# A change to a kernel

A Trainium2 kernel in raw Bass. Each change is traced through the code before it is run; then its result is given, and at the end why.

## The inputs

From the reference program:

~~~python
D_MODEL = 1024
BATCH = 1
SEQ = 512
DEPTH = 2
DEC_BATCH = 1
DEC_SEQ = 32
PAST_LEN = 256
CHUNK = 64
Q_BLOCK = 128
H_A = 4
D_A = D_MODEL // 16
DV_A = 2 * D_A
ATT_WIDTH = H_A * DV_A
H_M = 4
D_M = D_MODEL // 16
ML_WIDTH = H_M * D_M
CONV_CH = D_MODEL // 4
CONV_K = 3
MIX_WIDTH = ATT_WIDTH + ML_WIDTH + CONV_CH
H_X = 4
D_X = D_MODEL // H_X
N_MEM = 256
D_FF = -(-8 * D_MODEL // (3 * 256)) * 256
NUM_BUCKETS = 32
MAX_DISTANCE = 128
EPS = 1e-6
IN_WIDTHS = (H_A * 2 * D_A, H_A * 2 * D_A, H_A * DV_A, ML_WIDTH, ML_WIDTH, ML_WIDTH, ML_WIDTH, H_M, H_M, CONV_CH, CONV_CH, CONV_CH)
IN_COLS = sum(IN_WIDTHS)
kernel_name = 'hybrid_streaming_encoder_step'
~~~

The reference program's inputs, by name, type and shape:

~~~text
x_prompt: float32 [1, 512, 1024]
x_sample: float32 [1, 32, 1024]
mem_prompt: float32 [1, 256, 1024]
cache_att_k: float32 [2, 1, 256, 4, 128]
cache_att_v: float32 [2, 1, 256, 4, 128]
cache_mem_k: float32 [2, 1, 256, 4, 256]
cache_mem_v: float32 [2, 1, 256, 4, 256]
state_mlstm_C: float32 [2, 1, 4, 64, 64]
state_mlstm_n: float32 [2, 1, 4, 64]
state_mlstm_m: float32 [2, 1, 4]
state_conv: float32 [2, 1, 2, 256]
norm_mix: float32 [2, 1024]
w_in: float32 [2, 1024, 3336]
mlstm_gate_bias: float32 [2, 2, 4]
conv_w: float32 [2, 3, 256]
lambda_params: float32 [2, 4, 64]
norm_att_heads: float32 [2, 512]
norm_mlstm_heads: float32 [2, 256]
w_out: float32 [2, 1024, 1024]
norm_cross: float32 [2, 1024]
w_cq: float32 [2, 1024, 1024]
w_ck: float32 [2, 1024, 1024]
w_cv: float32 [2, 1024, 1024]
w_co: float32 [2, 1024, 1024]
norm_ffn: float32 [2, 1024]
w_gate: float32 [2, 1024, 2816]
w_up: float32 [2, 1024, 2816]
w_down: float32 [2, 2816, 1024]
rel_bias: float32 [32, 4]
norm_final: float32 [1024]
~~~

## The kernel

This version passes the check below. Parts that the changes do not touch are left out, as marked.

~~~python
import math
from contextlib import ExitStack
import concourse.bass as bass
import numpy as np
from concourse import mybir
F32 = mybir.dt.float32
F32R = mybir.dt.float32r
I32 = mybir.dt.int32
ALU = mybir.AluOpType
ACT = mybir.ActivationFunctionType
AX = mybir.AxisListType
P = 128
D = 1024
KT = D // P
SEQ, DEC, PAST, N_MEM = 512, 32, 256, 256
DEPTH = 2
T = SEQ + DEC
HALF = T // 2
HALVES = ((0, HALF), (HALF, T))
H_A, D_A, DV_A = 4, 64, 128
H_M, D_M, L_M = 4, 64, 64
NC_M = SEQ // L_M + 1
TM = NC_M * L_M
HC = H_M * NC_M
H_X, D_X = 4, 256
D_FF = 2816
FT = D_FF // P
FFH = FT // 2
EPS = 1e-6
MASKED = -1e30
BIAS_SCALE = 8.0
NQ = SEQ // P
OFF = {}
# ... lines 34 to 36 left out
    OFF[_n] = _at
    _at += _w
ML_FILL = [("qa", 1), ("ka", 1)]
ATT_FILL = [("va", 1), ("ck", 0), ("cv", 0), ("qa", 2), ("ka", 2), ("va", 2), ("qa", 3), ("ka", 3), ("va", 3),
            ("ck", 1), ("cv", 1), ("ck", 2), ("cv", 2), ("ck", 3), ("cv", 3), ("ck", 4), ("ck", 5)]
CROSS_FILL = [[("cq", 2), ("cq", 3), ("cv", 4), ("cv", 5)], [("cq", 4), ("cq", 5), ("ck", 6), ("ck", 7)],
              [("cq", 6), ("cq", 7), ("cv", 6), ("cv", 7)], []]
FINISHED = (4, 5, 0, 1, 2, 3)
KORD = (0, 1, 4, 5, 6, 7, 2, 3)
C_ID, C_ANTI, C_BLK, C_MASK, C_SEL, C_CHUNK, C_HOT = 0, 128, 256, 384, 448, 704, 713
C_ALL = C_HOT + 640
RAW, LA = 3, 1
NHL = LA + 1
# ... lines 50 to 70 left out
def build_units():
    units, tiles, steps = [], [], []
    def tile(kind, j):
        if kind in ("ml", "gates", "o", "b", "c", "h", "qa", "ka", "va"):
            name, jj = (("mq", "mk", "mv")[j // 2], j % 2) if kind == "ml" else (kind, j)
            parts, m = [("w_in", 0, KT, OFF[name] + P * jj, 0)], 8 if kind == "gates" else P
        elif kind in ("down0", "down1"):
            f = int(kind[-1])
            parts, m = [("w_down", f * FFH, 6, P * j, 0), ("w_down", f * FFH + 6, FFH - 6, P * j, 6)], P
        else:
            parts, m = [("w_" + kind, 0, KT, P * j, 0)], P
        out = []
        for n, (w, r0, nk, c0, k0) in enumerate(parts):
            units.append(dict(w=w, r0=r0, nk=nk, c0=c0, m=m, k0=k0, tile=len(tiles), slot=len(tiles) % 2,
                              first=n == 0, last=n == len(parts) - 1, kind=kind, j=j))
            cut = [0, nk] if kind in ("ck", "cv", "down0", "down1") else [0, KT - 1, KT] if (kind, j) in (("out", 0), ("out", 1)) else \
                [0, 2, 5, KT] if (kind, j) in (("gates", 0), ("cq", 0), ("gate", 0)) else [0, nk // 2, nk]
            out += [("unit", (len(units) - 1, a, b)) for a, b in zip(cut, cut[1:])]
        tiles.append((kind, j, len(units) - 1))
        return out
    def weave(phases, fill):
        items = []
        for f in fill:
            items += [(f, 0)] if f[0] in ("ck", "cv") else [(f, 0), (f, 1)]
        made, done = {}, 0
        for n, (before, behind) in enumerate(phases):
            steps.extend(before)
            upto = round((n + 1) * len(items) / len(phases))
            for f, half in items[done:upto]:
                if half == 0:
                    made[f] = tile(*f)
                steps.append(made[f][half])
                if f[0] == "ck" and f[1] % 2:
                    steps.append(("mk_turn", f[1] // 2))
            done = upto
            steps.extend(behind)
    steps.append(("pads", 0))
    gates = tile("gates", 0)
    steps.extend([gates[0], ("norm_sum", 0), gates[1], ("norm", 0), gates[2]])
    between = {0: [("params", 0)], 1: [("rows_scan", 0)], 2: [("rows_last", 0)], 3: [("rows_carry", 0)],
               4: [("rows_turn", 0)], 5: [("lam", 0)]}
    for n in range(6):
        steps.extend(tile("ml", n))
        steps.extend(between[n])
    for n in range(2):
        steps.extend(tile("o", n))
    ml = []
    for b in range(3):
        ml += [([(step, b)], []) for step in ("ml_score", "ml_turn", "ml_state", "ml_floor", "ml_out")]
    ml[-1][1].append(("a_turn", 0))
    weave(ml, [("c", 0), ("h", 0), ("b", 0), ("c", 1), ("h", 1), ("b", 1), ("qa", 0), ("ka", 0), ("va", 0)] + ML_FILL)
    jobs = [(h, i) for h in range(H_A) for i in range(NQ + 1)]
    phases = []
    finish = {0: [("f_square", 4)], 1: [("f_sum", 4)], 2: [("f_scale", 4), ("f_square", 5)], 3: [("f_sum", 5)], 4: [("f_scale", 5)]}
    for n in range(len(jobs) + 3):
        ph, behind = [], []
# ... lines 127 to 144 left out
        phases[(NQ + 1) * (H_A - 1) + n][0].append(("f_split", k))
    weave(phases[:-1], ATT_FILL)
    steps.extend(phases[-1][0])
    o0, o1 = tile("out", 0), tile("out", 1)
    steps.extend([o0[0], ("f_sum", H_A - 1), ("f_scale", H_A - 1), o1[0], ("f_split", KORD[-1]), o0[1], o1[1], ("stat", ("out", 0))])
    def residual(kind, m0=0):
        for m in range(m0, KT):
            steps.extend(tile(kind, m))
            if m and kind != "down0":
                steps.append(("stat", (kind, m - 1)))
        if kind != "down0":
            steps.append(("stat", (kind, KT - 1)))
    residual("out", 2)
    q0 = tile("cq", 0)
    steps.extend([q0[0], ("norm_sum", 1), q0[1], ("norm", 1), q0[2]])
    jobs = [(h, i) for h in range(H_X) for i in range(NQ + 1)]
    phases = []
    for n in range(len(jobs) + 3):
        ph = []
        if 2 <= n < len(jobs) + 2:
            ph.append(("x_prob", jobs[n - 2]))
        if n >= 3 and jobs[n - 3][1] == NQ:
            ph += [("x_mix", (jobs[n - 3][0], 0)), ("x_mix", (jobs[n - 3][0], 1))]
        if 1 <= n <= len(jobs):
            ph.append(("x_soft", jobs[n - 1]))
        if n < len(jobs):
            if jobs[n][1] == 0:
                ph.append(("x_keys", jobs[n][0]))
            ph.append(("x_score", jobs[n]))
        phases.append((ph, []))
    steps.extend(tile("cq", 1))
    at = 0
    for h in range(H_X):
        n = (NQ + 1) if h < H_X - 1 else len(phases) - at
        weave(phases[at:at + n], CROSS_FILL[h])
        at += n
    residual("co")
    g0 = tile("gate", 0)
    steps.extend([g0[0], ("norm_sum", 2), g0[1], ("norm", 2), g0[2]])
    for f in range(2):
# ... lines 185 to 187 left out
            steps.extend(tile("up", f * FFH + m))
        residual(f"down{f}")
    return units, tiles, steps
def banks_of(kind, j):
    banks = {"params": (0,), "norm_sum": (2,), "norm": (2, 3), "rows_last": (1,), "rows_carry": (2,), "rows_turn": (0,),
             "ml_score": (0, 1, 2, 3), "ml_turn": (0, 1, 2, 3), "ml_state": (0, 1, 2, 3), "ml_floor": (0,),
             "ml_out": (0, 1, 2, 3), "a_turn": (0, 1, 2, 3), "a_score": (0, 1), "a_prob": (2,), "a_mix": (3,),
             "mk_turn": (3,), "f_sum": (2,), "f_scale": (2, 3), "x_keys": (3,), "x_prob": (2,), "x_mix": (2, 3)}
    if kind == "x_score":
        return (job(j) % 2,)
    return banks.get(kind, ())
def job(j):
    return (NQ + 1) * j[0] + j[1]
class Plan:
    def __init__(self):
        self.units, self.tiles, self.steps = build_units()
        self.tile_of = {(k, j): (n, u) for n, (k, j, u) in enumerate(self.tiles)}
        self.slot_freed, freed = [], [0, 0]
        for n, (kind, _, _) in enumerate(self.tiles):
# ... lines 207 to 210 left out
        for kind, j in self.steps:
# ... lines 212 to 215 left out
PLAN = Plan()
SUMS = [step for step in PLAN.steps if step[0] in ("norm_sum", "f_sum")]
INS = ["x_prompt", "x_sample", "mem_prompt", "cache_att_k", "cache_att_v", "cache_mem_k", "cache_mem_v",
# ... lines 219 to 221 left out
OUTS = [("y_prompt", (1, SEQ, D)), ("y_sample", (1, DEC, D)),
# ... lines 223 to 229 left out
EVEN_ODD = ((0, D_M), (D_M, P))
def ml_blocks(b):
    return [(b, c) for c in range(NC_M - 1)] if b < 2 else [(0, NC_M - 1), (1, NC_M - 1)]
def att_shape(i):
    return (P, P * i, P * (i + 1)) if i < NQ else (DEC, SEQ, PAST + DEC)
def hybrid_streaming_encoder_step(nc, dram, out):
    ctx = ExitStack()
    with ctx:
        ctx.enter_context(nc.allow_non_contiguous_dma(reason="a few short rows of parameters and states"))
        def sb(name, shape, dt=F32):
            return ctx.enter_context(nc.sbuf_tensor(name, shape, dt))
        def sem(name):
            return ctx.enter_context(nc.semaphore(name))
# ... lines 243 to 245 left out
        raw = sb("raw", [P, RAW, KT, P])
        w_hi = sb("w_hi", [P, NHL, KT, P], F32R)
        w_lo = sb("w_lo", [P, NHL, KT, P], F32R)
# ... lines 249 to 287 left out
        def region(name, shape, dt=F32, at=None):
            words = int(np.prod(shape[1:]))
            if at is None:
                at = top[0]
                top[0] += (words + 7) // 8 * 8
            assert at + words <= size, (name, at + words, size)
            return nc.alloc_sbuf_tensor_at(name, shape, dt, offset=base + 4 * at)
        FW = FFH * T
        mkT = region("mkT", [P, KT, N_MEM])
        mv = region("mv", [P, 2, D])
# ... lines 298 to 366 left out
        def bank(name):
            return ctx.enter_context(nc.psum_tensor(name, [P, 512], F32))
        proj = [[bank(f"proj{s}{h}") for h in range(2)] for s in range(2)]
        wk = [bank(f"work{b}") for b in range(4)]
        raw_in = [sem(f"raw_in{r}") for r in range(RAW)]
        split_hi, split_lo = sem("split_hi"), sem("split_lo")
        unit_done = sem("unit_done")
        slot_free = [sem(f"slot_free{s}") for s in range(2)]
# ... lines 375 to 394 left out
        k_stored, mk_stored, mv_stored = sem("k_stored"), sem("mk_stored"), sem("mv_stored")
# ... lines 396 to 398 left out
        sems = [*raw_in, split_hi, split_lo, unit_done, *slot_free, *full, *free, params_in, bias_in, rows_spread, root_ready, xn_hi_s, xn_lo_s, xg_hi_s, xg_lo_s, sq_ready, sq_added, head_sq, pads_set,
                o_sig, biased, ls_in, ls_out, scan_done, carry_done, gate_in, gate_exp, diag_done, conv_done, lam_sums,
                lam_exp, lam_done, ml_exp, ml_dec, ml_h, *past_in, a_neg, a_exp, a_ready, *xmem_in, x_negd, x_exp, x_ready,
                xo_hi_s, hid_in, g_act_s, hid_hi_s, hid_lo_s, k_stored, mk_stored, mv_stored, *v_stored, stored, own_dve,
                own_act]
        units, tiles, steps = PLAN.units, PLAN.tiles, PLAN.steps
        def mixers_stored(e):
            e.wait_ge(stored, 16 * 10)
            e.wait_ge(k_stored, 32 * H_A)
            for r in range(2):
                e.wait_ge(v_stored[r], 32 * (H_A // 2))
        def head_tile(k):
            return att_o[:, k, :] if k < H_A else mq[:, k - H_A, 0:T] if k < 6 else oc[:, k - 6, :]
        def next_operand(name):
            return {"out": (g_cross, xg_hi, xg_lo), "co": (g_ffn, xg_hi, xg_lo), "down1": (g_next, xn_hi, xn_lo)}[name]
        def stat_at(j):
            return KT * ("out", "co", "down1").index(j[0]) + j[1]
        def splits_next(n, a, b):
            return b == units[n]["nk"] if (units[n]["kind"], units[n]["j"]) == ("out", 1) else a == 0
        def memory_stored(e):
            e.wait_ge(mk_stored, 16 * H_X)
            e.wait_ge(mv_stored, 16)
        def token_sums(pe, bank, x, columns):
            n = columns.shape[-1]
            for t in range(NQ):
                nc.tensor.matmul(bank[:, n * t:n * t + n], x[:, P * t:P * t + P], columns, start=True, stop=True)
            return nc.tensor.matmul(bank[0:DEC, n * NQ:n * NQ + n], x[:, SEQ:T], columns, start=True, stop=True)
        def inverse_root(v, settle, n):
            x, w, r = ms[:, 0:n], ms_work[:, 0:n], root[:, 0:n]
            settle(v.tensor_scalar(w.bitcast(I32), x.bitcast(I32), 1, None, ALU.logical_shift_right))
            settle(v.tensor_scalar(r.bitcast(I32), w.bitcast(I32), -1, 0x5F3759DF, ALU.mult, ALU.add))
            for step in range(3):
                settle(v.tensor_tensor(w, x, r, ALU.mult))
                settle(v.scalar_tensor_tensor(out=w, in0=w, scalar=-0.5, in1=r, op0=ALU.mult, op1=ALU.mult))
                last = v.scalar_tensor_tensor(out=r, in0=w, scalar=1.5, in1=r, op0=ALU.add, op1=ALU.mult)
                if step < 2:
                    settle(last)
            return last
        def tile_full(e, kind, j):
            e.wait_ge(unit_done, PLAN.tile_of[kind, j][1] + 1)
        def tile_read(e, kind, j):
            n = PLAN.tile_of[kind, j][0]
            e.wait_ge(slot_free[n % 2], PLAN.slot_freed[n])
        def bank_full(e, kind, j, b):
            e.wait_ge(full[b], PLAN.fills[kind, j, b])
        def bank_read(e, kind, j, b):
            e.wait_ge(free[b], PLAN.fills[kind, j, b])
        def banks_free(e, kind, j):
            for b in banks_of(kind, j):
                if PLAN.filled_before[kind, j][b]:
                    e.wait_ge(free[b], PLAN.filled_before[kind, j][b])
# ... lines 450 to 452 left out
        with nc.Block() as block:
# ... lines 454 to 514 left out
            def _(dve):
# ... lines 516 to 542 left out
                for k in range(KT):
                    dve.wait_ge(p_mh, k + 1)
                    nc.vector.tensor_tensor(mem_lo[:, k, :], proj[k % 2][1][:, 0:N_MEM], mem_hi[:, k, :].bitcast(F32), ALU.subtract).then_inc(p_ml, 1)
                for h in range(H_A):
                    dve.wait_ge(p_bm, h + 1)
                    nc.vector.tensor_scalar(bias8[:, h, :], proj[h % 2][0][:], BIAS_SCALE, None, ALU.mult).then_inc(p_bc, 1)
                dve.wait_ge(p_bc, H_A)
                nc.vector.memset(bias8[0:64, :, SEQ - 64:SEQ], MASKED)
        nc.all_engine_barrier()
        with nc.Fori(0, DEPTH) as L:
            with nc.Block() as block:
                @block.sync
                def _(sp):
                    def load(dst, src, s):
                        sp.dma_start(dst, src).then_inc(s, 16)
                    def weights(n):
                        if n < len(units):
                            u, r = units[n], n % RAW
                            if n >= RAW:
                                sp.wait_ge(split_lo, n - RAW + 1)
                            w = of(u["w"]).rearrange("l (k p) n -> p (l k) n", p=P)
                            load(raw[:, r, 0:u["nk"], 0:u["m"]], w[:, u["r0"]:u["r0"] + u["nk"], u["c0"]:u["c0"] + u["m"]], raw_in[r])
                    def of(name):
                        return dram[name][bass.ds(L, 1)]
                    def to(name):
                        return out[name][bass.ds(L, 1)]
                    def load_past(h):
                        r = h % 2
                        load(past_k[:, r], of("cache_att_k").rearrange("l b (t p) h d -> p (l b t) h d", p=P)[:, :, h, :], past_in[r])
                        load(past_v[:, r], of("cache_att_v").rearrange("l b (t p) h d -> p (l b t) h d", p=P)[:, :, h, :], past_in[r])
                    def load_memory(h):
                        r = h % 2
                        load(xk_raw[:, r], of("cache_mem_k").rearrange("l b (t p) h d -> p (l b t) h d", p=P)[:, :, h, :], xmem_in[r])
                        load(xv[:, r], of("cache_mem_v").rearrange("l b (t p) h d -> p (l b t) h d", p=P)[:, :, h, :], xmem_in[r])
# ... lines 577 to 594 left out
                    for kind, j in steps:
                        if kind == "unit":
# ... lines 597 to 600 left out
                                    weights(RAW + k)
                            if a == 0:
                                weights(n + LA + RAW)
                            if b < u["nk"]:
                                continue
                            if u["kind"] == "out" and u["j"] == 0:
                                sp.wait_ge(xn_lo_s, KT)
# ... lines 608 to 619 left out
                                    load(to("p_conv").rearrange("l b j (k p) -> p (l b j) k", p=P)[:, :, k], u_out[:, k, 0, :], stored)
                                    load(to("s_conv").rearrange("l b j (k p) -> p (l b j) k", p=P)[:, :, k], u_out[:, k, 1, :], stored)
                                n_stored += 4
                            if u["kind"] == "cv" and u["j"] == KT - 1:
                                tile_read(sp, "cv", KT - 1)
                                tile_read(sp, "cv", KT - 2)
                                load(to("p_mem_v").rearrange("l b (t p) h d -> p (l b t) (h d)", p=P), mv[:], mv_stored)
                        elif kind == "rows_turn":
                            sp.wait_ge(carry_done, 1)
# ... lines 629 to 664 left out
                def _(pe):
                    mm, tp = nc.tensor.matmul, nc.tensor.transpose
                    def operand(u, k):
# ... lines 668 to 675 left out
                        if kind in ("cq", "gate", "up"):
                            if (kind, u["j"]) in (("cq", 0), ("gate", 0)):
                                pe.wait_ge(xg_lo_s, (0 if kind == "cq" else KT) + kk + 1)
                            return xg_hi[:, kk, :], xg_lo[:, kk, :]
                        if kind in ("down0", "down1"):
                            if u["j"] == 0:
                                pe.wait_ge(hid_lo_s, u["r0"] - u["k0"] + kk + 1)
                            return hid_hi[:, kk, :], hid_lo[:, kk, :]
                        if (kind, u["j"]) == ("out", 0):
                            pe.wait_ge(xn_lo_s, KORD.index(kk) + 1)
                        return xn_hi[:, kk, :], xn_lo[:, kk, :]
                    def project(n, k_from, k_to):
                        u = units[n]
                        kind, t = u["kind"], u["tile"]
                        if k_from == 0:
                            pe.wait_ge(split_lo, n + 1)
                            if u["first"] and t >= 2:
                                pe.wait_ge(slot_free[t % 2], PLAN.slot_freed[t - 2])
                        for n_k in range(k_from, k_to):
                            k = KORD[n_k] if kind == "out" else n_k
                            xh, xl = operand(u, k)
                            wh, wl = w_hi[:, n % NHL, k, :], w_lo[:, n % NHL, k, :]
                            first, final = u["first"] and n_k == 0, u["last"] and n_k == u["nk"] - 1
                            pb = proj[u["slot"]]
                            if kind == "cv":
                                for tt in range(2):
                                    o, c = pb[tt][:, 0:P], slice(P * tt, P * tt + P)
                                    mm(o, xl[:, c], wh, start=first, stop=False)
                                    mm(o, xh[:, c], wl, start=False, stop=False)
                                    last = mm(o, xh[:, c], wh, start=False, stop=final)
# ... lines 706 to 761 left out
                            def spread(bank, q, more):
                                if j < 2:
                                    return mm(bank[:, 0:w], const[0:HC, C_SEL + P * j:C_SEL + P * j + P],
                                              diag[:, q, 0:8, :], start=True, stop=not more)
                                for n in range(2):
                                    last = mm(bank[:, L_M * n:L_M * n + L_M], const[0:HC, C_SEL + P * n:C_SEL + P * n + P],
                                              diag[:, q, 8, :], start=True, stop=not more)
                                    if more:
                                        last = mm(bank[:, L_M * n:L_M * n + L_M], ident, const[:, C_MASK:C_MASK + L_M],
                                                  start=False, stop=True)
                                return last
# ... lines 773 to 778 left out
                                    tile_read(pe, "ml", n)
# ... lines 780 to 827 left out
                            tile_read(pe, "va", h)
                            tile_read(pe, "ka", h)
                            tile_read(pe, "qa", h)
# ... lines 831 to 877 left out
                            tile_read(pe, "ck", 2 * j)
                            tile_read(pe, "ck", 2 * j + 1)
# ... lines 880 to 897 left out
                            tile_read(pe, "cq", 2 * h)
                            tile_read(pe, "cq", 2 * h + 1)
# ... lines 900 to 923 left out
                def _(act):
                    af = nc.scalar.activation
                    own = [0]
                    def settle(ins):
                        own[0] += 1
                        ins.then_inc(own_act, 1)
                        act.wait_ge(own_act, own[0])
                    def split(n):
                        if n < len(units):
                            act.wait_ge(raw_in[n % RAW], 16 * (n // RAW + 1))
                            if n >= NHL:
                                act.wait_ge(unit_done, n - NHL + 1)
                            u = units[n]
                            if u["kind"] == "gates":
                                src = raw[:, n % RAW, :, 0:8].rearrange("p k (q h) -> p k q h", q=2)
                                dst = w_hi[:, n % NHL, :, 0:64].rearrange("p k (q h) -> p k q h", q=2)[:, :, :, 0:H_M]
                                for q in range(2):
                                    last = af(dst[:, :, q, :], src[:, :, q, :], ACT.Copy)
                                last.then_inc(split_hi, 1)
                            else:
                                af(w_hi[:, n % NHL, 0:u["nk"], :], raw[:, n % RAW, 0:u["nk"], :], ACT.Copy).then_inc(split_hi, 1)
                    def evacuate(n):
                        u = units[n]
                        kind, j = u["kind"], u["j"]
                        if not u["last"]:
                            return
                        if kind == "ck":
                            act.wait_ge(unit_done, n + 1)
                            af(mkT[:, j, :], proj[u["slot"]][0][:, 0:N_MEM], ACT.Copy).then_inc(slot_free[u["slot"]], 1)
                        elif kind == "cv":
                            act.wait_ge(unit_done, n + 1)
                            for tt in range(2):
                                af(mv[:, tt, P * j:P * j + P], proj[u["slot"]][tt][:, 0:P], ACT.Copy).then_inc(slot_free[u["slot"]], 1)
                        elif (kind, j) == ("o", 1):
                            tile_read(act, "o", 0)
                            tile_read(act, "o", 1)
                            af(mo[:], mo[:], ACT.Sigmoid).then_inc(o_sig, 1)
                        elif kind == "gate":
                            if j == 0:
                                memory_stored(act)
                            tile_read(act, "gate", j)
                            af(g_act[:, j % 2, :], g_act[:, j % 2, :], ACT.Silu).then_inc(g_act_s, 1)
                        elif kind == "up":
                            act.wait_ge(hid_in, j + 1)
                            af(hid_hi[:, j % FFH, :], hid[:, j % 2, :], ACT.Copy).then_inc(hid_hi_s, 1)
                    for n in range(LA):
                        split(n)
                    for kind, j in steps:
                        if kind == "unit":
                            n, a, b = j
                            if splits_next(n, a, b):
                                split(n + LA)
                            if b == units[n]["nk"]:
                                evacuate(n)
                        elif kind == "norm":
                            bank_full(act, kind, j, 2)
                            af(rstd[:, SEQ:T], wk[2][:, 0:DEC], ACT.Copy).then_inc(free[2], 1)
                            bank_full(act, kind, j, 3)
                            af(rstd[:, 0:SEQ], wk[3][:], ACT.Copy).then_inc(free[3], 1)
                        elif kind == "stat":
                            (name, k), g, hi, q = j, *next_operand(j[0])[:2], stat_at(j)
# ... lines 985 to 990 left out
                            else:
                                if k >= 3 or q >= KT:
                                    act.wait_ge(sq_added, (KT - 1) * (q // KT) + max(k - 2, 0))
                                af(sq[:, k % 2, :], xT[:, k, :], ACT.Square).then_inc(sq_ready, 1)
                            af(hi[:, k, :], xT[:, k, :], ACT.Copy, scale=g[:, k:k + 1]).then_inc(xg_hi_s, 1)
                        elif kind == "rows_scan":
                            act.wait_ge(ls_in, 1)
# ... lines 998 to 1068 left out
                                tile_full(act, "va", H_A - 1)
# ... lines 1070 to 1082 left out
                        elif kind == "x_prob":
# ... lines 1084 to 1086 left out
                            if h >= 2:
                                bank_full(act, "x_mix", (h - 2, 1), 2)
                            af(pT[:, h % 2, :, q0:q0 + m], wk[2][:, 0:2 * m].rearrange("p (t m) -> p t m", t=2), ACT.Copy).then_inc(free[2], 1)
                        elif kind == "x_mix":
                            k = 2 * j[0] + j[1]
                            if k == 0:
                                tile_full(act, "out", KT - 1)
                            bank_full(act, kind, j, 3)
                            af(xn_hi[:, k, 0:SEQ], wk[3][:, 0:SEQ], ACT.Copy).then_inc(xo_hi_s, 1)
                            bank_full(act, kind, j, 2)
                            af(xn_hi[:, k, SEQ:T], wk[2][:, 0:DEC], ACT.Copy).then_inc(xo_hi_s, 1)
                @block.vector
                def _(dve):
                    v = nc.vector
                    own = [0]
                    def settle(ins):
                        own[0] += 1
                        ins.then_inc(own_dve, 1)
                        dve.wait_ge(own_dve, own[0])
                    def split(n):
                        if n < len(units):
                            dve.wait_ge(split_hi, n + 1)
                            u, r, s = units[n], n % RAW, n % NHL
                            if u["kind"] == "gates":
                                for q in range(2):
                                    dst = slice(32 * q, 32 * q + H_M)
                                    last = v.tensor_tensor(w_lo[:, s, :, dst], raw[:, r, :, H_M * q:H_M * q + H_M],
                                                           w_hi[:, s, :, dst].bitcast(F32), ALU.subtract)
                                last.then_inc(split_lo, 1)
                            else:
                                v.tensor_tensor(w_lo[:, s, 0:u["nk"], :], raw[:, r, 0:u["nk"], :],
                                                w_hi[:, s, 0:u["nk"], :].bitcast(F32), ALU.subtract).then_inc(split_lo, 1)
                    def evacuate(n):
                        u = units[n]
                        kind, j, s = u["kind"], u["j"], u["slot"]
                        if not u["last"] or kind in ("ck", "cv"):
                            return
                        def scaled(dst, by=1.0, rows=slice(0, P)):
                            for h, (a, b) in enumerate(HALVES):
                                src = proj[s][h][rows, 0:HALF]
                                if by == 1.0:
                                    last = v.tensor_tensor(dst[:, a:b], src, rstd[rows, a:b], ALU.mult)
                                else:
                                    last = v.scalar_tensor_tensor(out=dst[:, a:b], in0=src, scalar=by, in1=rstd[rows, a:b],
                                                                  op0=ALU.mult, op1=ALU.mult)
                                last.then_inc(slot_free[s], 1)
                            return last
                        dve.wait_ge(unit_done, n + 1)
                        if kind == "gates":
                            for h, (a, b) in enumerate(HALVES):
                                v.tensor_tensor(gst[:, 0, a:b], proj[s][h][0:H_M, 0:HALF], rstd[0:H_M, a:b], ALU.mult)
                                v.tensor_tensor(gst[:, 1, a:b], proj[s][h][32:32 + H_M, 0:HALF], rstd[32:32 + H_M, a:b],
                                                ALU.mult).then_inc(slot_free[s], 1)
                            tile_read(dve, "gates", 0)
                            dve.wait_ge(bias_in, 16)
# ... lines 1142 to 1180 left out
                        elif kind == "b":
                            v.tensor_tensor(oc[:, j, 0:HALF], ybuf[:, 0:HALF], proj[s][0][:, 0:HALF], ALU.mult).then_inc(slot_free[s], 1)
                            k = SEQ - HALF
                            v.tensor_tensor(oc[:, j, HALF:SEQ], ybuf[:, HALF:SEQ], proj[s][1][:, 0:k], ALU.mult)
                            v.tensor_tensor(oc[:, j, SEQ:T], ybuf[:, SEQ + 2:T + 2], proj[s][1][:, k:HALF], ALU.mult).then_inc(slot_free[s], 1)
                            v.tensor_copy(u_out[:, j, 1, :], ubuf[:, T + 2:T + 4]).then_inc(conv_done, 1)
                        elif kind in ("out", "co", "down0", "down1"):
                            for h, (a, b) in enumerate(HALVES):
                                v.tensor_tensor(xT[:, j, a:b], xT[:, j, a:b], proj[s][h][:, 0:HALF], ALU.add).then_inc(slot_free[s], 1)
                        elif kind == "gate":
                            if j == 0:
                                memory_stored(dve)
                            scaled(g_act[:, j % 2, :])
                        elif kind == "up":
                            scaled(hid[:, j % 2, :])
                            tile_read(dve, "up", j)
                            dve.wait_ge(g_act_s, j + 1)
                            v.tensor_tensor(hid[:, j % 2, :], hid[:, j % 2, :], g_act[:, j % 2, :], ALU.mult).then_inc(hid_in, 1)
                            dve.wait_ge(hid_hi_s, j + 1)
                            v.tensor_tensor(hid_lo[:, j % FFH, :], hid[:, j % 2, :], hid_hi[:, j % FFH, :].bitcast(F32), ALU.subtract).then_inc(hid_lo_s, 1)
                    def roots(kind, j, width, heads):
                        n = (NQ + 1) * heads
                        m = n - heads
                        v.tensor_scalar(ms[:, 0:m], wk[2][:, 0:m], 1.0 / width, EPS, ALU.mult, ALU.add)
                        v.tensor_scalar(ms[0:DEC, m:n], wk[2][0:DEC, m:n], 1.0 / width, EPS, ALU.mult, ALU.add).then_inc(free[2], 1)
                        bank_read(dve, kind, j, 2)
                        inverse_root(v, settle, n).then_inc(root_ready, 1)
                    for n in range(LA):
                        split(n)
                    for kind, j in steps:
                        if kind == "unit":
                            n, a, b = j
                            if splits_next(n, a, b):
                                split(n + LA)
                            if b == units[n]["nk"]:
                                evacuate(n)
                        elif kind == "pads":
# ... lines 1218 to 1252 left out
                            def scan(path, op):
                                for n, (a, b) in enumerate(zip(path, path[1:])):
                                    d = 1 << n
                                    v.tensor_copy(rows[:, b, 0:d], rows[:, a, 0:d])
                                    settle(v.tensor_tensor(rows[:, b, d:L_M], rows[:, a, d:L_M], rows[:, a, 0:L_M - d], op))
# ... lines 1258 to 1262 left out
                            def at(o, c):
                                return rown[:, o:o + HC].rearrange("o (h c) -> o h c", c=NC_M)[:, :, c]
# ... lines 1265 to 1338 left out
                            def update(n, before, after, final):
                                for e, (a, b) in enumerate(EVEN_ODD):
                                    for x, bk, c in ((0, e, slice(L_M * n, L_M * n + L_M)), (1, 2 + e, slice(n, n + 1))):
                                        if before is None:
                                            last = v.tensor_copy(after[x][a:b], wk[bk][a:b, c])
                                        else:
                                            last = v.scalar_tensor_tensor(out=after[x][a:b], in0=before[x][a:b], scalar=dec[a:b, n:n + 1],
                                                                          in1=wk[bk][a:b, c], op0=ALU.mult, op1=ALU.add)
                                        if final:
                                            last.then_inc(free[bk], 1)
                                if not final:
                                    settle(last)
# ... lines 1351 to 1420 left out
                        elif kind == "f_scale":
                            g = g_att[:, j:j + 1] if j < H_A else g_ml[:, j - H_A:j - H_A + 1]
                            for b, (c0, c1) in ((2, (SEQ, T)), (3, (0, SEQ))):
                                bank_full(dve, kind, j, b)
                                x = head_tile(j)[:, c0:c1]
                                v.scalar_tensor_tensor(out=x, in0=x, scalar=g, in1=wk[b][:, 0:c1 - c0], op0=ALU.mult, op1=ALU.mult).then_inc(free[b], 1)
                        elif kind == "f_split":
                            dve.wait_ge(xn_hi_s, KORD.index(j) + 1)
                            v.tensor_tensor(xn_lo[:, j, :], head_tile(j), xn_hi[:, j, :].bitcast(F32), ALU.subtract).then_inc(xn_lo_s, 1)
                        elif kind == "x_keys":
                            bank_full(dve, kind, j, 3)
                            v.tensor_copy(xkT[:, j % 2], wk[3][:].rearrange("p (d t) -> p d t", d=2)).then_inc(free[3], 1)
                        elif kind == "x_score":
                            m, b, r = att_shape(j[1])[0], job(j) % 2, job(j) % 3
                            bank_full(dve, kind, j, b)
                            settle(v.tensor_reduce(x_max[0:m, r:r + 1], wk[b][0:m, 0:N_MEM], AX.X, ALU.max))
                            v.tensor_scalar(x_neg[0:m, r:r + 1], x_max[0:m, r:r + 1], -(D_X ** -0.5), None, ALU.mult).then_inc(x_negd, 1)
                        elif kind == "x_soft":
                            m, b, r = att_shape(j[1])[0], job(j) % 2, job(j) % 3
# ... lines 1440 to 1442 left out
                        elif kind == "x_mix":
                            k = 2 * j[0] + j[1]
                            dve.wait_ge(xo_hi_s, 2 * k + 1)
                            v.tensor_tensor(xn_lo[:, k, 0:SEQ], wk[3][:, 0:SEQ], xn_hi[:, k, 0:SEQ].bitcast(F32), ALU.subtract).then_inc(free[3], 1)
                            dve.wait_ge(xo_hi_s, 2 * k + 2)
                            v.tensor_tensor(xn_lo[:, k, SEQ:T], wk[2][:, 0:DEC], xn_hi[:, k, SEQ:T].bitcast(F32), ALU.subtract).then_inc(free[2], 1)
            for s in sems:
                nc.gpsimd.sem_clear(s)
            nc.all_engine_barrier()
        names = ("e_sum", "e_own", "e_root", "e_xg", "e_t", "e_y", "e_out")
        e_sum, e_own, e_root, e_xg, e_t, e_y, e_out = (sem(n) for n in names)
        with nc.Block() as block:
            @block.scalar
            def _(act):
                for k in range(KT):
                    if k >= 2:
                        act.wait_ge(e_t, k - 1)
                    nc.scalar.activation(y_tmp[:, k % 2, :], xT[:, k, :], ACT.Copy, scale=g_next[:, k:k + 1]).then_inc(e_xg, 1)
            @block.tensor
            def _(pe):
                token_sums(pe, wk[2], ssum, ones[:, 0:1]).then_inc(e_sum, 1)
                for k in range(KT):
                    pe.wait_ge(e_xg, k + 1)
                    if k >= 2:
                        pe.wait_ge(e_y, k - 1)
                    for t in range(NQ):
                        nc.tensor.transpose(proj[k % 2][0][:, P * t:P * t + P], y_tmp[:, k % 2, P * t:P * t + P], ident)
                    nc.tensor.transpose(wk[k % 2][0:DEC, 0:P], y_tmp[:, k % 2, SEQ:T], ident).then_inc(e_t, 1)
# ... lines 1471 to 1474 left out
                def settle(ins):
                    own[0] += 1
                    ins.then_inc(e_own, 1)
                    dve.wait_ge(e_own, own[0])
# ... lines 1479 to 1490 left out
            def _(sp):
                for n in range(2):
                    sp.wait_ge(e_y, KT // 2 * (n + 1))
                    c = slice(D // 2 * n, D // 2 * (n + 1))
                    sp.dma_start(out["y_prompt"].rearrange("o (t p) d -> p (o t) d", p=P)[:, :, c], y_st[:, 0:NQ, c]).then_inc(e_out, 16)
                    sp.dma_start(out["y_sample"][0][:, c], y_st[0:DEC, NQ, c]).then_inc(e_out, 16)
                sp.wait_ge(e_out, 64)
def kernel(**inputs):
# ... lines 1499 to 1505 left out
    for name, a in given.items():
        arrays[f"in_{name}"] = a
        dram[name] = nc.dram_tensor(f"in_{name}", a.shape, mybir.dt.from_np(a.dtype), kind="ExternalInput").ap()
    dram["by_distance"] = nc.dram_tensor("by_distance", (H_A, 640), F32).ap()
    for name, shape in OUTS:
        out[name] = nc.dram_tensor(f"out_{name}", shape, F32, kind="ExternalOutput").ap()
# ... lines 1512 to 1515 left out
~~~

## The check

Each version is built for the chip and then run in the instruction-level simulator with its race detector on. The run must end, and the outputs must be finite and agree with the reference within bounds. A version can fail by a data race, a semaphore race, a deadlock, NaN or inf, wrong values, a read of memory that it has not written, or a refusal by the build. The simulator fills memory that was never written with NaN and refuses most reads of bytes that still belong to an earlier tile.

## Change 1, to the kernel above

~~~diff
--- before.py
+++ after.py
@@ -37,10 +37,11 @@
     OFF[_n] = _at
     _at += _w
 ML_FILL = [("qa", 1), ("ka", 1)]
-ATT_FILL = [("va", 1), ("ck", 0), ("cv", 0), ("qa", 2), ("ka", 2), ("va", 2), ("qa", 3), ("ka", 3), ("va", 3),
-            ("ck", 1), ("cv", 1), ("ck", 2), ("cv", 2), ("ck", 3), ("cv", 3), ("ck", 4), ("ck", 5)]
-CROSS_FILL = [[("cq", 2), ("cq", 3), ("cv", 4), ("cv", 5)], [("cq", 4), ("cq", 5), ("ck", 6), ("ck", 7)],
-              [("cq", 6), ("cq", 7), ("cv", 6), ("cv", 7)], []]
+ATT_FILL = [("va", 1), ("ck", 0), ("ck", 1), ("qa", 2), ("ka", 2), ("va", 2), ("qa", 3), ("ka", 3), ("va", 3),
+            ("cv", 0), ("ck", 2), ("ck", 3), ("cv", 1), ("ck", 4)]
+TAIL_FILL = [("ck", 5)]
+CROSS_FILL = [[("cq", 2), ("cq", 3), ("cv", 2)], [("cq", 4), ("cq", 5), ("ck", 6), ("ck", 7)],
+              [("cq", 6), ("cq", 7), ("cv", 3)]]
 FINISHED = (4, 5, 0, 1, 2, 3)
 KORD = (0, 1, 4, 5, 6, 7, 2, 3)
 C_ID, C_ANTI, C_BLK, C_MASK, C_SEL, C_CHUNK, C_HOT = 0, 128, 256, 384, 448, 704, 713
@@ -77,21 +78,28 @@
         elif kind in ("down0", "down1"):
             f = int(kind[-1])
             parts, m = [("w_down", f * FFH, 6, P * j, 0), ("w_down", f * FFH + 6, FFH - 6, P * j, 6)], P
+        elif kind == "cv":
+            parts, m = [("w_cv", 0, KT // 2, 2 * P * j, 0), ("w_cv", KT // 2, KT // 2, 2 * P * j, KT // 2)], 2 * P
         else:
             parts, m = [("w_" + kind, 0, KT, P * j, 0)], P
         out = []
         for n, (w, r0, nk, c0, k0) in enumerate(parts):
             units.append(dict(w=w, r0=r0, nk=nk, c0=c0, m=m, k0=k0, tile=len(tiles), slot=len(tiles) % 2,
                               first=n == 0, last=n == len(parts) - 1, kind=kind, j=j))
-            cut = [0, nk] if kind in ("ck", "cv", "down0", "down1") else [0, KT - 1, KT] if (kind, j) in (("out", 0), ("out", 1)) else \
+            cut = [0, nk] if kind in ("ck", "down0", "down1", "cv") else [0, KT - 1, KT] if (kind, j) in (("out", 0), ("out", 1)) else \
                 [0, 2, 5, KT] if (kind, j) in (("gates", 0), ("cq", 0), ("gate", 0)) else [0, nk // 2, nk]
+            if kind == "co" and j < 2:
+                cut = [0, 2, 4, 6, KT]
+            if (kind, j) == ("out", 0):
+                cut = [0, 3, KT - 1, KT]
             out += [("unit", (len(units) - 1, a, b)) for a, b in zip(cut, cut[1:])]
         tiles.append((kind, j, len(units) - 1))
         return out
+    turn = []
     def weave(phases, fill):
         items = []
         for f in fill:
-            items += [(f, 0)] if f[0] in ("ck", "cv") else [(f, 0), (f, 1)]
+            items += [(f, 0)] if f[0] == "ck" else [(f, 0), (f, 1)]
         made, done = {}, 0
         for n, (before, behind) in enumerate(phases):
             steps.extend(before)
@@ -100,10 +108,12 @@
                 if half == 0:
                     made[f] = tile(*f)
                 steps.append(made[f][half])
-                if f[0] == "ck" and f[1] % 2:
-                    steps.append(("mk_turn", f[1] // 2))
+                steps.extend(turn)
+                turn[:] = [("mk_turn", f[1] // 2)] if f[0] == "ck" and f[1] % 2 else []
             done = upto
             steps.extend(behind)
+        steps.extend(turn)
+        turn[:] = []
     steps.append(("pads", 0))
     gates = tile("gates", 0)
     steps.extend([gates[0], ("norm_sum", 0), gates[1], ("norm", 0), gates[2]])
@@ -116,7 +126,7 @@
         steps.extend(tile("o", n))
     ml = []
     for b in range(3):
-        ml += [([(step, b)], []) for step in ("ml_score", "ml_turn", "ml_state", "ml_floor", "ml_out")]
+        ml += [([(step, b) for step in phase], []) for phase in (("ml_score",), ("ml_floor", "ml_turn"), ("ml_state",), ("ml_out",), ())]
     ml[-1][1].append(("a_turn", 0))
     weave(ml, [("c", 0), ("h", 0), ("b", 0), ("c", 1), ("h", 1), ("b", 1), ("qa", 0), ("ka", 0), ("va", 0)] + ML_FILL)
     jobs = [(h, i) for h in range(H_A) for i in range(NQ + 1)]
@@ -145,8 +155,10 @@
         phases[(NQ + 1) * (H_A - 1) + n][0].append(("f_split", k))
     weave(phases[:-1], ATT_FILL)
     steps.extend(phases[-1][0])
+    weave([([], []) for _ in TAIL_FILL], TAIL_FILL)
     o0, o1 = tile("out", 0), tile("out", 1)
-    steps.extend([o0[0], ("f_sum", H_A - 1), ("f_scale", H_A - 1), o1[0], ("f_split", KORD[-1]), o0[1], o1[1], ("stat", ("out", 0))])
+    steps.extend([("f_sum", H_A - 1), o0[0], ("f_scale", H_A - 1), o0[1], ("f_split", KORD[-1]), o1[0], o0[2], o1[1],
+                  ("stat", ("out", 0))])
     def residual(kind, m0=0):
         for m in range(m0, KT):
             steps.extend(tile(kind, m))
@@ -159,12 +171,13 @@
     steps.extend([q0[0], ("norm_sum", 1), q0[1], ("norm", 1), q0[2]])
     jobs = [(h, i) for h in range(H_X) for i in range(NQ + 1)]
     phases = []
-    for n in range(len(jobs) + 3):
+    for n in range(len(jobs) + 4):
         ph = []
         if 2 <= n < len(jobs) + 2:
             ph.append(("x_prob", jobs[n - 2]))
-        if n >= 3 and jobs[n - 3][1] == NQ:
-            ph += [("x_mix", (jobs[n - 3][0], 0)), ("x_mix", (jobs[n - 3][0], 1))]
+        for d in range(2):
+            if 0 <= n - 3 - d < len(jobs) and jobs[n - 3 - d][1] == NQ:
+                ph.append(("x_mix", (jobs[n - 3 - d][0], d)))
         if 1 <= n <= len(jobs):
             ph.append(("x_soft", jobs[n - 1]))
         if n < len(jobs):
@@ -173,12 +186,14 @@
             ph.append(("x_score", jobs[n]))
         phases.append((ph, []))
     steps.extend(tile("cq", 1))
-    at = 0
-    for h in range(H_X):
-        n = (NQ + 1) if h < H_X - 1 else len(phases) - at
-        weave(phases[at:at + n], CROSS_FILL[h])
-        at += n
-    residual("co")
+    for h in range(H_X - 1):
+        weave(phases[(NQ + 1) * h:(NQ + 1) * (h + 1)], CROSS_FILL[h])
+    rest = [ph for ph, _ in phases[(NQ + 1) * (H_X - 1):]]
+    o0, o1 = tile("co", 0), tile("co", 1)
+    for ph, part in zip(rest, (o0[0], o0[1], o0[2], o1[0], o1[1], o1[2], None, None, None)):
+        steps.extend(ph + ([part] if part else []))
+    steps.extend([o0[3], o1[3], ("stat", ("co", 0))])
+    residual("co", 2)
     g0 = tile("gate", 0)
     steps.extend([g0[0], ("norm_sum", 2), g0[1], ("norm", 2), g0[2]])
     for f in range(2):
@@ -413,11 +428,16 @@
             return {"out": (g_cross, xg_hi, xg_lo), "co": (g_ffn, xg_hi, xg_lo), "down1": (g_next, xn_hi, xn_lo)}[name]
         def stat_at(j):
             return KT * ("out", "co", "down1").index(j[0]) + j[1]
-        def splits_next(n, a, b):
-            return b == units[n]["nk"] if (units[n]["kind"], units[n]["j"]) == ("out", 1) else a == 0
+        def to_split(n, a, b):
+            pair = units[n]["kind"] in ("out", "co")
+            if pair and units[n]["j"] == 0 and b == KT:
+                return [n + LA + 1]
+            return [n + LA] if a == 0 and not (pair and units[n]["j"] == 1) else []
         def memory_stored(e):
             e.wait_ge(mk_stored, 16 * H_X)
             e.wait_ge(mv_stored, 16)
+        def wide(w):
+            return w.rearrange("p k c -> p (k c)").rearrange("p (k c) -> p k c", c=2 * P)
         def token_sums(pe, bank, x, columns):
             n = columns.shape[-1]
             for t in range(NQ):
@@ -561,7 +581,8 @@
                             if n >= RAW:
                                 sp.wait_ge(split_lo, n - RAW + 1)
                             w = of(u["w"]).rearrange("l (k p) n -> p (l k) n", p=P)
-                            load(raw[:, r, 0:u["nk"], 0:u["m"]], w[:, u["r0"]:u["r0"] + u["nk"], u["c0"]:u["c0"] + u["m"]], raw_in[r])
+                            dst = wide(raw[:, r]) if u["m"] > P else raw[:, r, 0:u["nk"], 0:u["m"]]
+                            load(dst, w[:, u["r0"]:u["r0"] + u["nk"], u["c0"]:u["c0"] + u["m"]], raw_in[r])
                     def of(name):
                         return dram[name][bass.ds(L, 1)]
                     def to(name):
@@ -620,9 +641,9 @@
                                     load(to("p_conv").rearrange("l b j (k p) -> p (l b j) k", p=P)[:, :, k], u_out[:, k, 0, :], stored)
                                     load(to("s_conv").rearrange("l b j (k p) -> p (l b j) k", p=P)[:, :, k], u_out[:, k, 1, :], stored)
                                 n_stored += 4
-                            if u["kind"] == "cv" and u["j"] == KT - 1:
-                                tile_read(sp, "cv", KT - 1)
-                                tile_read(sp, "cv", KT - 2)
+                            if u["kind"] == "cv" and u["j"] == H_X - 1:
+                                tile_read(sp, "cv", H_X - 1)
+                                tile_read(sp, "cv", H_X - 2)
                                 load(to("p_mem_v").rearrange("l b (t p) h d -> p (l b t) (h d)", p=P), mv[:], mv_stored)
                         elif kind == "rows_turn":
                             sp.wait_ge(carry_done, 1)
@@ -698,8 +719,9 @@
                             first, final = u["first"] and n_k == 0, u["last"] and n_k == u["nk"] - 1
                             pb = proj[u["slot"]]
                             if kind == "cv":
+                                wh, wl = wide(w_hi[:, n % NHL])[:, k, :], wide(w_lo[:, n % NHL])[:, k, :]
                                 for tt in range(2):
-                                    o, c = pb[tt][:, 0:P], slice(P * tt, P * tt + P)
+                                    o, c = pb[tt][:, 0:2 * P], slice(P * tt, P * tt + P)
                                     mm(o, xl[:, c], wh, start=first, stop=False)
                                     mm(o, xh[:, c], wl, start=False, stop=False)
                                     last = mm(o, xh[:, c], wh, start=False, stop=final)
@@ -941,7 +963,8 @@
                                     last = af(dst[:, :, q, :], src[:, :, q, :], ACT.Copy)
                                 last.then_inc(split_hi, 1)
                             else:
-                                af(w_hi[:, n % NHL, 0:u["nk"], :], raw[:, n % RAW, 0:u["nk"], :], ACT.Copy).then_inc(split_hi, 1)
+                                nt = u["nk"] * u["m"] // P
+                                af(w_hi[:, n % NHL, 0:nt, :], raw[:, n % RAW, 0:nt, :], ACT.Copy).then_inc(split_hi, 1)
                     def evacuate(n):
                         u = units[n]
                         kind, j = u["kind"], u["j"]
@@ -953,7 +976,7 @@
                         elif kind == "cv":
                             act.wait_ge(unit_done, n + 1)
                             for tt in range(2):
-                                af(mv[:, tt, P * j:P * j + P], proj[u["slot"]][tt][:, 0:P], ACT.Copy).then_inc(slot_free[u["slot"]], 1)
+                                af(mv[:, tt, D_X * j:D_X * j + D_X], proj[u["slot"]][tt][:, 0:D_X], ACT.Copy).then_inc(slot_free[u["slot"]], 1)
                         elif (kind, j) == ("o", 1):
                             tile_read(act, "o", 0)
                             tile_read(act, "o", 1)
@@ -971,8 +994,8 @@
                     for kind, j in steps:
                         if kind == "unit":
                             n, a, b = j
-                            if splits_next(n, a, b):
-                                split(n + LA)
+                            for next_n in to_split(n, a, b):
+                                split(next_n)
                             if b == units[n]["nk"]:
                                 evacuate(n)
                         elif kind == "norm":
@@ -1114,8 +1137,9 @@
                                                            w_hi[:, s, :, dst].bitcast(F32), ALU.subtract)
                                 last.then_inc(split_lo, 1)
                             else:
-                                v.tensor_tensor(w_lo[:, s, 0:u["nk"], :], raw[:, r, 0:u["nk"], :],
-                                                w_hi[:, s, 0:u["nk"], :].bitcast(F32), ALU.subtract).then_inc(split_lo, 1)
+                                nt = u["nk"] * u["m"] // P
+                                v.tensor_tensor(w_lo[:, s, 0:nt, :], raw[:, r, 0:nt, :],
+                                                w_hi[:, s, 0:nt, :].bitcast(F32), ALU.subtract).then_inc(split_lo, 1)
                     def evacuate(n):
                         u = units[n]
                         kind, j, s = u["kind"], u["j"], u["slot"]
@@ -1210,8 +1234,8 @@
                     for kind, j in steps:
                         if kind == "unit":
                             n, a, b = j
-                            if splits_next(n, a, b):
-                                split(n + LA)
+                            for next_n in to_split(n, a, b):
+                                split(next_n)
                             if b == units[n]["nk"]:
                                 evacuate(n)
                         elif kind == "pads":
@@ -1446,8 +1470,7 @@
                             v.tensor_tensor(xn_lo[:, k, 0:SEQ], wk[3][:, 0:SEQ], xn_hi[:, k, 0:SEQ].bitcast(F32), ALU.subtract).then_inc(free[3], 1)
                             dve.wait_ge(xo_hi_s, 2 * k + 2)
                             v.tensor_tensor(xn_lo[:, k, SEQ:T], wk[2][:, 0:DEC], xn_hi[:, k, SEQ:T].bitcast(F32), ALU.subtract).then_inc(free[2], 1)
-            for s in sems:
-                nc.gpsimd.sem_clear(s)
+            nc.gpsimd.sem_clear(range(sems[0].num, sems[-1].num + 1))
             nc.all_engine_barrier()
         names = ("e_sum", "e_own", "e_root", "e_xg", "e_t", "e_y", "e_out")
         e_sum, e_own, e_root, e_xg, e_t, e_y, e_out = (sem(n) for n in names)
~~~

### Trace

1. The hunks in order.
- Fill lists: ATT_FILL is reordered, TAIL_FILL is new, and CROSS_FILL has three lists. `cv` has indices 0..3.
- `tile`: `cv` becomes two units of 4 k-tiles by 256 columns. New cuts are set for `co` j<2 and for `out` 0.
- `weave`: `mk_turn` is delayed by one item.
- ml phases: `ml_floor` moves before `ml_turn`, with an empty fifth phase.
- Attention tail: new order of the `out` 0/1 pieces.
- Cross phases: 24 instead of 23, and the two `x_mix` of a head are one phase apart. The last head is interleaved with the pieces of `co` 0/1.
- `to_split` replaces `splits_next` on ACT and DVE.
- `wide` views of raw, w_hi and w_lo; `cv` load, split, matmul and evacuation use 256 columns.
- SP memory-value store: `cv` index H_X-1.
- `sem_clear` takes one range.

2. `wide`. A slot of raw is [128, 8, 128], 1024 words per partition. Flattened and regrouped with c=256 it is [128, 4, 256], still 1024 words. The load source is w[:, r0:r0+4, 256j:256j+256], the same shape. The split uses nt = 4*256//128 = 8, the whole slot. For gates (m=8) the other branch is taken. For down units m=128 gives nt = nk, as before. Does the matmul read past what was split? `wide(w_hi[:, n % NHL])[:, k, :]` with k 0..3 stays within 1024 words. It closes.

3. `cv` accumulation. The first unit has `first` with n_k==0, so start=True at its first matmul in each of pb[0] and pb[1]; the second unit starts nothing and stops at n_k==3. Output is 256 fp32, 1 KiB, inside a bank. Evacuation writes mv[:, tt, 256j:256j+256] for j 0..3, covering all 1024 columns, once per tt, so two slot_free increments per tile as before. ACT returns early for the unit that is not last. How `operand` adds k0 is partly left out; the printed hid_lo_s wait, `u["r0"] - u["k0"] + kk + 1`, shows kk is offset by k0 for split tiles. Nothing printed contradicts it.

4. `to_split` around `out` 0 (unit n). At a==0 it splits n+1. At b==KT it splits n+2, where ACT waits unit_done >= n+1. Unit n finishes in o0[2], after o1[0] and before o1[1], so PE reaches it. o1 at a==0 splits nothing. `out` 2 (unit n+2) at a==0 splits n+3. Each unit is split once and in order. Slot n%2 is overwritten only after unit n is done. It closes.

5. SP at o1[0] calls weights(n+5), waiting split_lo >= n+3, which comes only after unit n is complete. Is anything SP issues later needed to complete unit n? Weights up to n+4 were already issued at o0[0]. Past keys and memory are loaded elsewhere, in lines partly left out; for the `out` pair no phase remains in between. For the `co` pair, head 3's load has to have been issued before phase 18; its ring half r=1 was released with head 1. The lines are left out, so this stays open but is not a finding.

6. Phase order of the ml steps. ACT, DVE and PE all walk the same list and the Plan computes `fills` and `filled_before` from it. The bodies of `ml_floor` and `ml_turn` are left out. No visible operand shows a conflict.

7. Range clear. It covers raw_in[0] to own_act by number. The middle and last creation lines are partly left out; creation follows the list where printed. No failure can be drawn from it.

8. Cross phases by number. Jobs are (h, i), five per head: the job with i==NQ is 4, 9, 14, 19. `x_mix (h, d)` is in phase n with n-3-d equal to that job:
- head 0: phases 7 and 8
- head 1: phases 12 and 13
- head 2: phases 17 and 18
- head 3: phases 22 and 23
Keys of head 3 are in phase 15; `ck` 6,7 were in the fill of phases 5..9. `cv` 3 was in phases 10..14. These orders hold.

9. The interleave. `rest` starts at (NQ+1)*(H_X-1) = 15, nine phases 15..23. The zip places o0[0] behind 15, o0[1] behind 16, o0[2] behind 17, o1[0] behind 18, o1[1] behind 19 and o1[2] behind 20. With cut [0, 2, 4, 6, 8], o0[2] runs k = 4 and 5. For kind "co" `k = KORD[n_k] if kind == "out" else n_k`, so k is not permuted. Its moving operands are xn_hi[:, k] and xn_lo[:, k].

10. Who writes xn_hi[:, 5]? ACT in `x_mix` with `k = 2 * j[0] + j[1]`, hence (2, 1), from wk[3] and wk[2], after `bank_full(act, kind, j, 3)`. DVE then writes xn_lo[:, 5] and increments free[3] and free[2]. PE fills those banks in its own `x_mix` step, which by step 8 is in phase 18. PE walks `steps` in order: phase 17 holds `x_mix (2, 0)`, giving k=4, then o0[2] with k=4 and k=5, and only then phase 18 with `x_mix (2, 1)`. So the projection asks for k=5 before PE has issued the matmuls that produce it.

11. Check of neighbours: o0[0] (k 0,1) and o0[1] (k 2,3) come after phases 8 and 13 and are fine. o1[2] (k 4,5) is behind phase 20 and is fine. o0[3] and o1[3] come after phase 23. Only o0[2] is one phase early, and the new split of `x_mix` over two phases is what puts (2, 1) behind it.

12. What happens then? The operand's wait for `co` is in the left-out part of `operand`. The passing code placed `co` 0 right behind `x_mix (3, 1)`, and xn_lo is signalled there only by free[3] and free[2], so PE has to wait on a count of those. A wait for tile 5 in o0[2] asks for increments that DVE gives only after PE fills the banks in `x_mix (2, 1)`, further down PE's own stream. PE stops, full[3] never advances, and neither ACT nor DVE gets past (2, 1). Should the wait be placed only on tiles 6 and 7, k=5 would be read before ACT's later write, which waits for PE's `x_mix (2, 1)`: wrong values instead of a hang.

13. Weighing. The early use of k=5 is certain on every schedule. With a per-tile or per-unit wait it is a circular wait, and that is the likelier form since every other wait in the printed part of `operand` is per k. Wrong values are the second possibility. The split, cv and semaphore-clear changes show no fault in the printed lines. The forecast is a hang of PE at the third piece of `co` 0.

Verdict before the run: it deadlocks (chance of passing: 5 in 100).

### Result

The version failed with a data race.

~~~text
RaceCondition: Single-core race (core 0)
WRITE(out_p_mem_v) without proper synchronization with prior op WRITE(out_p_mem_v) that updates mv_stored to 16, but this WRITE only waited on mv_stored >= 0. Both are SDMA packets (numbered per (queue, engine) ring, over the whole run, in the order their producers registered them): prior is packets on HWDGE queue of SP (qSPDynamicHW) engines 0,1,2,3,4,5,6,7,8,9,10,11,12,13,14,15 (#139 on engine 0); current is packets on HWDGE queue of SP (qSPDynamicHW) engines 0,1,2,3,4,5,6,7,8,9,10,11,12,13,14,15 (#141 on engine 0): same ring (engine 0), but no packet from #139 up to (not including) #141 car [cut]
Prior Instruction I-861 :  SP DMACopy wait:S[slot_free1]>=45 out=[dt.float32@out_p_mem_v_set:R[SP_tmp_625][[1024, 128], [131072, 2], [1, 1024]], R64[SP_bcreg1_lo:SP_bcreg1_hi]] in=[dt.float32@mv_50_set:[[2048, 128], [1024, 2], [1, 1024]], R64[SP_bcreg1_lo:SP_bcreg1_hi]] queue=qSPDynamicHW mode=Copy oob_is_err=True cce_op=AluOpType.bypass single_packet=False ant_dge_precooked=True  update:S[mv_stored]+=16
Current Instruction I-866 :  SP DMACopy wait:S[slot_free1]>=45 out=[dt.float32@out_p_mem_v_set:R[SP_tmp_625][[1024, 128], [131072, 2], [1, 1024]], R64[SP_bcreg1_lo:SP_bcreg1_hi]] in=[dt.float32@mv_50_set:[[2048, 128], [1024, 2], [1, 1024]], R64[SP_bcreg1_lo:SP_bcreg1_hi]] queue=qSPDynamicHW mode=Copy oob_is_err=True cce_op=AluOpType.bypass single_packet=False ant_dge_precooked=True  update:S[mv_stored]+=16
~~~

## Trying a fix

Prior I-861 and current I-866 both copy `mv` to `out_p_mem_v` behind `slot_free1` >= 45, each adding 16 to `mv_stored`; nothing waits between them. The ring explanation is cut. The change makes each `cv` tile two units with `nk` = 4 and the same `j`. SP's test `u["kind"] == "cv" and u["j"] == H_X - 1` follows only `b < u["nk"]`, so it holds at (0, 4) of both units and the store is issued twice. A repair must issue it once; `u["last"]` does, as both `evacuate` functions already do. A wait would keep a needless second store. Steps 10 and 11 hold too: `o0[2]` needs k = 5 before `x_mix (2, 1)` in phase 18, so the pieces from `o0[2]` on must move one phase later.

~~~diff
--- before.py
+++ after.py
@@ -191,5 +191,5 @@
     rest = [ph for ph, _ in phases[(NQ + 1) * (H_X - 1):]]
     o0, o1 = tile("co", 0), tile("co", 1)
-    for ph, part in zip(rest, (o0[0], o0[1], o0[2], o1[0], o1[1], o1[2], None, None, None)):
+    for ph, part in zip(rest, (o0[0], o0[1], None, o0[2], o1[0], o1[1], o1[2], None, None)):
         steps.extend(ph + ([part] if part else []))
     steps.extend([o0[3], o1[3], ("stat", ("co", 0))])
@@ -642,5 +642,5 @@
                                     load(to("s_conv").rearrange("l b j (k p) -> p (l b j) k", p=P)[:, :, k], u_out[:, k, 1, :], stored)
                                 n_stored += 4
-                            if u["kind"] == "cv" and u["j"] == H_X - 1:
+                            if u["kind"] == "cv" and u["j"] == H_X - 1 and u["last"]:
                                 tile_read(sp, "cv", H_X - 1)
                                 tile_read(sp, "cv", H_X - 2)
~~~

One store remains, and `mv_stored` reaches the 16 that `memory_stored` awaits. `o0[2]` now follows phase 18 and `o1[2]` follows phase 21, so k = 4 and 5 are both produced first; the nine entries still match nine phases. The remaining risk is in left-out lines: the wait in `operand` for `co`, SP's loads while it waits at `o1[0]`, the new `ml_floor` order and the semaphore range. A pass is more likely than not. Chance of passing: 72 in 100.

The patched version passed the check.

The patched version passes, though it was not run on a chip. The guard cures the doubled store. The shifted `co` pieces put k = 5 behind `x_mix (2, 1)`, but no run tested that hunk alone. "the pieces from `o0[2]` on must move one phase later" is too strong: the order of k requires it of `o0[2]` alone. The patch gives up the earlier places of `o1[0]` to `o1[2]`. The forecast's risks rest on left-out lines.

## Why change 1 failed

The rule comes from the message and the Trainium skill's DMA page: a shared queue does not order the writes of two DMAs; the wait for the full semaphore count does. Before the change each `cv` tile was one unit with one piece, so the store was single.

On a chip the first store already waits for the whole tile, so both likely write the same bytes, harmless in themselves. However, `memory_stored` waits for `mv_stored` 16, which increments of two DMAs in flight can fill together. Whether later writes then reach `mv` under a running store depends on region overlays that are left out, so harm on a chip is unclear.

For the `co` pieces the rule is that PE follows `steps` in order, so a piece belongs behind the `x_mix` that makes its operands. Before the change `residual("co")` followed every phase.

The trace in hindsight. No step visited the `cv` branch of SP. Step 1 listed "SP memory-value store: `cv` index H_X-1" and nothing followed it up. Step 3 noted that ACT "returns early for the unit that is not last" but did not ask whether SP has such a guard. Step 13's statement that the cv changes show no fault in the printed lines is therefore false.

The order in steps 9 to 11 recounts correctly, and the patched version no longer has it: `o0[2]` stands behind phase 18. No run shows whether the old order hangs. The deadlock that step 13 and the verdict forecast is not what the run gave. Step 13 named the `co` fault as the first failure, although `cv` 3 lies in the fill of phases 10 to 14, so the doubled store is issued earlier.

To carry over. When a tile is split into several units, check every engine's per-unit code for actions meant once per tile, DMA stores included, and see that each is issued for one unit only: by a test of `last` where it needs the finished tile, as here, or of `first` where it belongs at the start, as in the `slot_free` wait of `project`.
